# A change to a kernel

A Trainium2 kernel in Tile. Each change is traced through the code before it is run; then its result is given, and at the end why.

## The reference

~~~python
import math
import jax, jax.numpy as jnp
from jax import lax
import numpy as np
D_MODEL = 1024
BATCH = 1
SEQ = 2048
DEPTH = 1
CHUNK = 64
D_MIX = D_MODEL
D_SSM = D_MIX // 2
D_ATT = D_MIX - D_SSM
SSM_GROUP = 16
N_SSM_GROUPS = D_SSM // SSM_GROUP
SSM_STATE = 64
HEAD_DIM = 64
N_HEADS = D_ATT // HEAD_DIM
LEFT_CHUNKS = 8
BAND = (LEFT_CHUNKS + 1) * CHUNK
MAX_REL = 128
D_FF = -(-8 * D_MODEL // (3 * 256)) * 256
D_IN = D_SSM + 3 * D_ATT
EPS = 1e-6
DT_MIN = 1e-3
DT_MAX = 1e-1
kernel_name = "hymba_s5_chunked_attention_block"
def rmsnorm(x, g):
    xf = x.astype(jnp.float32)
    y = xf * lax.rsqrt(jnp.mean(xf * xf, axis=-1, keepdims=True) + EPS)
    return (y * g.astype(jnp.float32)).astype(x.dtype)
def s5_mixer(u, lam_re, lam_im, log_dt, b_re, b_im, c_re, c_im, d_skip, w_glu, b_glu):
    bsz, seq, _ = u.shape
    f32 = jnp.float32
    uf = u.astype(f32).reshape(bsz, seq, N_SSM_GROUPS, SSM_GROUP)
    lam = lax.complex(lam_re.astype(f32), lam_im.astype(f32))
    dt = jnp.exp(log_dt.astype(f32))[:, None]
    lam_bar = jnp.exp(lam * dt)
    b_mat = lax.complex(b_re.astype(f32), b_im.astype(f32))
    b_bar = ((lam_bar - 1.0) / lam)[..., None] * b_mat
    bu = jnp.einsum('bsgh,gph->bsgp', uf.astype(jnp.complex64), b_bar)
    a = jnp.broadcast_to(lam_bar, bu.shape)
    def combine(left, right):
        a_l, b_l = left
        a_r, b_r = right
        return a_r * a_l, a_r * b_l + b_r
    _, states = lax.associative_scan(combine, (a, bu), axis=1)
    c_mat = lax.complex(c_re.astype(f32), c_im.astype(f32))
    y = jnp.einsum('bsgp,ghp->bsgh', states, c_mat).real + d_skip.astype(f32) * uf
    y = jax.nn.gelu(y.reshape(bsz, seq, D_SSM))
    y = y * jax.nn.sigmoid(y @ w_glu.astype(f32) + b_glu.astype(f32))
    return y.astype(u.dtype)
def chunked_attention(q, k, v, rel_bias):
    bsz, seq, _ = q.shape
    n_chunks = seq // CHUNK
    shp = (bsz, n_chunks, CHUNK, N_HEADS, HEAD_DIM)
    qc, kc, vc = q.reshape(shp), k.reshape(shp), v.reshape(shp)
    pad = ((0, 0), (LEFT_CHUNKS, 0), (0, 0), (0, 0), (0, 0))
    kp, vp = jnp.pad(kc, pad), jnp.pad(vc, pad)
    kb = jnp.concatenate([kp[:, j:j + n_chunks] for j in range(LEFT_CHUNKS + 1)], axis=2)
    vb = jnp.concatenate([vp[:, j:j + n_chunks] for j in range(LEFT_CHUNKS + 1)], axis=2)
    key_chunk = jnp.arange(n_chunks)[:, None] - LEFT_CHUNKS + (jnp.arange(BAND) // CHUNK)[None, :]
    valid = key_chunk >= 0
    rel = jnp.arange(BAND)[None, :] - LEFT_CHUNKS * CHUNK - jnp.arange(CHUNK)[:, None]
    idx = jnp.clip(rel, -MAX_REL, MAX_REL) + MAX_REL
    bias = rel_bias.astype(jnp.float32)[:, idx]
    scores = jnp.einsum('bnqhd,bnkhd->bhnqk', qc, kb).astype(jnp.float32) / math.sqrt(HEAD_DIM)
    scores = scores + bias[None, :, None, :, :]
    scores = jnp.where(valid[None, None, :, None, :], scores, -1e30)
    probs = jax.nn.softmax(scores, axis=-1)
    out = jnp.einsum('bhnqk,bnkhd->bnqhd', probs.astype(v.dtype), vb)
    return out.reshape(bsz, seq, D_ATT)
def setup_inputs(seed: int = 0) -> dict:
    key = jax.random.key(seed)
    ks = jax.random.split(key, 24)
    f32 = jnp.float32
    L, G, P, H = DEPTH, N_SSM_GROUPS, SSM_STATE, SSM_GROUP
    def nrm(k, shape, scale):
        return jax.random.normal(k, shape, f32) * scale
    def gain(k, n):
        return 1.0 + 0.05 * jax.random.normal(k, (L, n), f32)
    lam_re = -0.5 + 0.01 * jax.random.normal(ks[3], (L, G, P), f32)
    lam_im = math.pi * jnp.arange(P, dtype=f32)[None, None, :] + 0.01 * jax.random.normal(ks[4], (L, G, P), f32)
    log_dt = jax.random.uniform(ks[5], (L, G), f32, math.log(DT_MIN), math.log(DT_MAX))
    return {
        "x": jax.random.normal(ks[0], (BATCH, SEQ, D_MODEL), f32),
        "norm_mix_g": gain(ks[1], D_MODEL),
        "w_in": nrm(ks[2], (L, D_MODEL, D_IN), D_MODEL ** -0.5),
        "ssm_lam_re": lam_re,
        "ssm_lam_im": lam_im,
        "ssm_log_dt": log_dt,
        "ssm_b_re": nrm(ks[6], (L, G, P, H), (2.0 * H) ** -0.5),
        "ssm_b_im": nrm(ks[7], (L, G, P, H), (2.0 * H) ** -0.5),
        "ssm_c_re": nrm(ks[8], (L, G, H, P), (2.0 * P) ** -0.5),
        "ssm_c_im": nrm(ks[9], (L, G, H, P), (2.0 * P) ** -0.5),
        "ssm_d": nrm(ks[10], (L, G, H), 1.0),
        "ssm_w_glu": nrm(ks[11], (L, D_SSM, D_SSM), D_SSM ** -0.5),
        "ssm_b_glu": nrm(ks[12], (L, D_SSM), 0.02),
        "attn_rel_bias": nrm(ks[13], (L, N_HEADS, 2 * MAX_REL + 1), 0.5),
        "norm_ssm_out_g": gain(ks[14], D_SSM),
        "norm_att_out_g": gain(ks[15], D_ATT),
        "w_out": nrm(ks[16], (L, D_MIX, D_MODEL), D_MIX ** -0.5),
        "norm_ffn_g": gain(ks[17], D_MODEL),
        "w_gate": nrm(ks[18], (L, D_MODEL, D_FF), D_MODEL ** -0.5),
        "w_up": nrm(ks[19], (L, D_MODEL, D_FF), D_MODEL ** -0.5),
        "w_down": nrm(ks[20], (L, D_FF, D_MODEL), D_FF ** -0.5),
        "norm_final_g": 1.0 + 0.05 * jax.random.normal(ks[21], (D_MODEL,), f32),
    }
def reference(x, norm_mix_g, w_in, ssm_lam_re, ssm_lam_im, ssm_log_dt, ssm_b_re, ssm_b_im,
              ssm_c_re, ssm_c_im, ssm_d, ssm_w_glu, ssm_b_glu, attn_rel_bias,
              norm_ssm_out_g, norm_att_out_g, w_out, norm_ffn_g, w_gate, w_up, w_down,
              norm_final_g):
    for l in range(DEPTH):
        h = rmsnorm(x, norm_mix_g[l])
        proj = h @ w_in[l]
        u_ssm = proj[..., :D_SSM]
        q = proj[..., D_SSM:D_SSM + D_ATT]
        k = proj[..., D_SSM + D_ATT:D_SSM + 2 * D_ATT]
        v = proj[..., D_SSM + 2 * D_ATT:]
        y_ssm = s5_mixer(u_ssm, ssm_lam_re[l], ssm_lam_im[l], ssm_log_dt[l], ssm_b_re[l], ssm_b_im[l],
                         ssm_c_re[l], ssm_c_im[l], ssm_d[l], ssm_w_glu[l], ssm_b_glu[l])
        y_att = chunked_attention(q, k, v, attn_rel_bias[l])
        mixed = jnp.concatenate([rmsnorm(y_ssm, norm_ssm_out_g[l]),
                                 rmsnorm(y_att, norm_att_out_g[l])], axis=-1)
        x = x + mixed @ w_out[l]
        h2 = rmsnorm(x, norm_ffn_g[l])
        x = x + (jax.nn.silu(h2 @ w_gate[l]) * (h2 @ w_up[l])) @ w_down[l]
    return rmsnorm(x, norm_final_g)
_drawn_inputs = setup_inputs
def setup_inputs(seed=0):
    import zlib
    import numpy as np
    out = dict(_drawn_inputs(seed))
    spreads = {}
    factors = {'ssm_lam_re': 200.0,
     'ssm_b_glu': 8.0,
     'ssm_lam_im': 35.184,
     'ssm_log_dt': 40.232,
     'ssm_b_re': 49.168,
     'ssm_b_im': 49.328,
     'ssm_c_re': 49.432,
     'ssm_c_im': 49.312}
    for name, (base, spread) in spreads.items():
        noise = np.random.default_rng([zlib.crc32(name.encode()), seed]).standard_normal(out[name].shape)
        drawn = base * np.exp(spread * noise) if base else spread * noise
        out[name] = __import__('jax').numpy.asarray(drawn.astype(out[name].dtype))
    for name, factor in factors.items():
        out[name] = (out[name] * factor).astype(out[name].dtype)
    return out
~~~

## The kernel

This version passes the check below. Parts that the changes do not touch are left out, as marked.

~~~python
import math
from contextlib import ExitStack
from itertools import chain, cycle, islice
import concourse.bass as bass
import concourse.tile as tile
from concourse import mybir
from concourse.masks import make_identity
F32 = mybir.dt.float32
F32R = mybir.dt.float32r
I32 = mybir.dt.int32
AF = mybir.ActivationFunctionType
ALU = mybir.AluOpType
AX = mybir.AxisListType
P = 128
SEQ, D = 2048, 1024
KT = D // P
DS = 512
# ... lines 18 to 23 left out
SB = 512
NSB = SEQ // SB
FF = 2816
NF = FF // P
HALF = 1024
EPS = 1e-6
LAG = 2
WB = 3
OPEN, GSTART = 119, 122
R1 = 13
SGB = 2
ON_POOL = 2, 5, 7
# ... lines 36 to 55 left out
F2 = NF // 2
# ... lines 57 to 60 left out
TAILF = 9, 10, 20, 21
class Ordered:
    def __init__(self, tc):
        self.tc = tc
    def matmul(self, *a, **b):
        return self.tc.keep_in_program_order(self.tc.nc.tensor.matmul(*a, **b))
    def transpose(self, *a, **b):
        return self.tc.keep_in_program_order(self.tc.nc.tensor.transpose(*a, **b))
class Pinned:
    def __init__(self, tc, eng):
        self.tc, self.eng = tc, eng
    def __getattr__(self, name):
        f = getattr(self.eng, name)
        return lambda *a, **b: self.tc.keep_in_program_order(f(*a, **b))
class K:
    def __init__(self, tc, io):
        self.tc, self.nc, self.io = tc, tc.nc, io
        self.n = 0
        self.te = Ordered(tc)
        self.ta = self.te if PINA else tc.nc.tensor
        self.V, self.A, self.Q = (Pinned(tc, e) for e in (tc.nc.vector, tc.nc.scalar, tc.nc.sync))
    def pk(self):
        return self.tc.alloc_tile_pool(name="pk", bufs=1, side="right", reuse_waits="tile")
    def t(self, pool, tag, shape, dt=F32, **kw):
        self.n += 1
        return pool.tile(list(shape), dt, tag=tag, name=f"{tag}_{self.n}", **kw)
def f32(ap):
    return ap.bitcast(F32)
def newton(k, pool, ps, n, w, V=None):
    V = V or k.nc.vector
    v, f, y, o = (k.t(pool, t, [P, w], bufs=2) for t in ("nv", "nf", "ny", "no"))
    V.tensor_scalar(v[:], ps, 1.0 / n, EPS, op0=ALU.mult, op1=ALU.add)
    V.tensor_copy(f[:], v[:].bitcast(I32))
    V.tensor_scalar(f[:], f[:], -0.5, 1597463007.0, op0=ALU.mult, op1=ALU.add)
    V.tensor_copy(y[:].bitcast(I32), f[:])
    V.tensor_scalar(v[:], v[:], -0.5, None, op0=ALU.mult)
    for a, b in ((y, o), (o, y), (y, o)):
        V.tensor_tensor(f[:], a[:], a[:], op=ALU.mult)
        V.tensor_tensor(f[:], f[:], v[:], op=ALU.mult)
        V.scalar_tensor_tensor(b[:], f[:], 1.5, a[:], op0=ALU.add, op1=ALU.mult)
    return o
def tok_sums(k, te, ps, c, sq):
    for i in range(4):
        te.matmul(ps[:, c + i : c + i + 1], sq[:, i * P : (i + 1) * P], k.ones[:], start=True, stop=True)
# ... lines 105 to 125 stand in the diff
    te.matmul(out, wlo, xhi, start=False, stop=last, **kw)
def split(k, hi, lo, raw, lo_eng=None, hi_eng=None):
    nc = k.nc
    (hi_eng or nc.scalar).copy(hi, raw)
    (lo_eng or nc.gpsimd).tensor_tensor(lo, raw, f32(hi), op=ALU.subtract)
def ssm_prologue(k, ident, S):
    tc, nc, io = k.tc, k.nc, k.io
    V = nc.vector
    with tc.tile_pool(name="pro", bufs=1) as p:
        lr, li, ld = (k.t(p, n, [P, NPR]) for n in ("lr", "li", "ld"))
        nc.gpsimd.dma_start(lr[:], io["lam_re"])
        nc.gpsimd.dma_start(li[:], io["lam_im"])
        nc.gpsimd.dma_start(ld[:], io["log_dt"])
        br, bi, cr, ci = (k.t(p, n, [P, NPR, CH]) for n in ("br", "bi", "cr", "ci"))
        nc.gpsimd.dma_start(br[:], io["b_re"])
        nc.gpsimd.dma_start(bi[:], io["b_im"])
        nc.gpsimd.dma_start(cr[:], io["c_re"])
        nc.gpsimd.dma_start(ci[:], io["c_im"])
        ddt = k.t(p, "ddt", [CH, NG])
        nc.gpsimd.dma_start(ddt[:], io["ssm_d"])
# ... lines 146 to 151 left out
        def ts(in0, s1, s2=None, op0=ALU.mult, op1=ALU.add):
            o = sm()
            if s2 is None:
# ... lines 155 to 229 left out
        def cmul(our, oui, xr, xi, yr, yi, shape, neg=False, eng=V, tag="cm"):
            n = math.prod(shape)
            w = 576 if eng is V else 64
            ops = (ALU.add, ALU.subtract) if neg else (ALU.subtract, ALU.add)
            def v(m):
                a = k.t(p, tag + m, [P, w])[:, :n]
                if len(shape) == 3:
                    return a.rearrange("p (a b c) -> p a b c", a=shape[0], b=shape[1])
                return a.rearrange("p (a b) -> p a b", a=shape[0])
            for out, op, y1, y2 in ((our, ops[0], yr, yi), (oui, ops[1], yi, yr)):
                t1, t2 = v("1"), v("2")
                eng.tensor_tensor(t1, xr, y1, op=ALU.mult)
                eng.tensor_tensor(t2, xi, y2, op=ALU.mult)
                eng.tensor_tensor(out, t1, t2, op=op)
        def transposes(pk, b_, wt):
            bst = k.t(pk, "bst", [P, 8, 2, NS], bufs=2)
            for q in range(4):
                ps = k.t(k.pro_psum, "pp", [P, 512])[:].rearrange("p (a b) -> p a b", a=4)
                for c in range(2):
                    k.te.transpose(ps[:, c, :], wt[c][:, q].rearrange("p j c -> p (j c)"), ident[:])
                nc.scalar.copy(bst[:, 2 * q : 2 * q + 2].rearrange("p g c n -> p c g n"), ps[:, :2].rearrange("p c (g n) -> p c g n", g=2))
# ... lines 251 to 262 left out
        def extend(tr, ti, base, n, **kw):
            def b(a):
                return a[:, :, base : base + 1].to_broadcast([P, NPR, n])
            o = 1 if tr.shape[2] == 9 else 0
            cmul(tr[:, :, base + 1 : base + 1 + n], ti[:, :, base + 1 : base + 1 + n],
                 tr[:, :, o : o + n], ti[:, :, o : o + n], b(tr), b(ti), [NPR, n], **kw)
# ... lines 269 to 281 left out
        def products(out, n, xr, xi, yr, yi, neg):
# ... lines 283 to 294 left out
        for b_ in range(4):
            qs = slice(4 * b_, 4 * b_ + 4)
            _, vt = pair(9)
            yield from products(vt, 9, pc(pr, qs, 9), pc(pi, qs, 9), cc(cr, qs, 9), cc(ci, qs, 9), True)
# ... lines 299 to 303 left out
        for b_ in range(4):
            qs = slice(4 * b_, 4 * b_ + 4)
            _, wt = pair(L)
            yield from products(wt, L, rc(pr, qs), rc(pi, qs), cc(bbr, qs, L), cc(bbi, qs, L), False)
            wts.append(wt)
        a8 = S["a8"]
        G, kw = nc.gpsimd, dict(eng=nc.gpsimd, tag="cp")
        G.tensor_copy(a8[:, 0, :, 0:1], pr[:, :, 8:9])
        G.tensor_copy(a8[:, 1, :, 0:1], pi[:, :, 8:9])
        for b_ in (0, 1, 3):
            extend(a8[:, 0], a8[:, 1], b_, b_ + 1, **kw)
        G.tensor_copy(a8[:, :, :, 8:9], a8[:, :, :, 7:8])
        for b_ in (0, 1, 3):
            extend(a8[:, 0, :, 8:], a8[:, 1, :, 8:], b_, b_ + 1, **kw)
        for n, e in enumerate((0, 7, 15)):
# ... lines 319 to 331 left out
        for b_ in range(4):
            vgs.append(k.t(pk, "vg", [P, 8, P], bufs=4))
            nc.sync.dma_start(vgs[b_][:], S["v"].rearrange("q g c n m -> (c n) (q g) m")[:, 8 * b_ : 8 * b_ + 8, :P])
        yield
        for b_ in range(4):
# ... lines 337 to 339 left out
            for g0 in (0, 4):
                ps = k.t(k.pro_psum, "pp", [P, 512])[:].rearrange("p (a b) -> p a b", a=4)
                for g in range(4):
                    k.te.matmul(ps[:CH, g, :], bb[:, 8 * b_ + g0 + g, :], vg[:, g0 + g, :], start=True, stop=True)
                nc.scalar.copy(kt[:, g0 : g0 + 4, :], ps[:CH])
# ... lines 345 to 351 left out
def u_phase(k, ident, S, aw, front):
    tc, nc, io = k.tc, k.nc, k.io
    with ExitStack() as cx:
        po = cx.enter_context(tc.tile_pool(name="uo", side="right", bufs=1, reuse_waits="tile"))
        p1 = cx.enter_context(tc.tile_pool(name="u1", side="right", bufs=1, reuse_waits="tile"))
        psum = cx.enter_context(tc.tile_pool(name="ups", bufs=6, space=bass.MemoryType.PSUM, reuse_waits="tile"))
# ... lines 358 to 361 left out
        te, V, A, Q = k.te, k.V, k.A, k.Q
# ... lines 363 to 368 left out
        def load(b):
            xts = [ring(q) for q in range(KT)]
            for q, xt in enumerate(xts):
                Q.dma_start(xt[:], io["xp"][q * P : (q + 1) * P, 2 * b : 2 * b + 2, :].rearrange("p j c -> p (j c)"))
            return xts
        def operands(b, xts, work=0, each=None):
            X[b] = []
            for q, xt in enumerate(xts):
                hi, lo = pair(b, q)
                A.copy(hi[:], xt[:])
                V.tensor_tensor(lo[:], xt[:], f32(hi[:]), op=ALU.subtract)
                X[b].append((hi, lo))
# ... lines 381 to 383 left out
        def first(each):
            X[0] = []
            for q in range(KT):
                if q % 4 == 0:
                    raw = k.t(aw, "w", [P, 4, 512], bufs=WB)
                xt = ring(q)
                nc.sync.dma_start(raw[:, q % 4], io["w_u"][q * P : (q + 1) * P, :])
                nc.sync.dma_start(xt[:], io["xp"][q * P : (q + 1) * P, :2, :].rearrange("p j c -> p (j c)"))
                nc.scalar.activation(wh[:, q, :], raw[:, q % 4], AF.Copy, scale=k.gm[:, q : q + 1])
                nc.vector.scalar_tensor_tensor(wl[:, q, :], raw[:, q % 4], k.gm[:, q : q + 1], f32(wh[:, q, :]),
                                               op0=ALU.mult, op1=ALU.subtract)
                hi, lo = pair(0, q)
                nc.scalar.copy(hi[:], xt[:])
                nc.vector.tensor_tensor(lo[:], xt[:], f32(hi[:]), op=ALU.subtract)
                X[0].append((hi, lo))
                each(q)
        def squares(b):
            ST[b] = ss = k.t(p1, "ss", [P, 4], bufs=4)
            for i in range(2):
                xn = k.t(aw, "w", [P, 2, D], bufs=WB)
                Q.dma_start(xn[:], io["x"].rearrange("(h p j) d -> j h p d", p=P, j=L)[2 * b + i].rearrange("h p d -> p h d"))
                for h in range(2):
                    A.activation(xn[:, h], xn[:, h], AF.Square, accum_out=ss[:, 2 * i + h : 2 * i + h + 1])
        def mm(b, f, ps, q):
            fs = slice(f * P, (f + 1) * P)
            mm3(te, ps[:], wh[:, q, fs], wl[:, q, fs], X[b][q][0][:], X[b][q][1][:], q == 0, q == KT - 1)
        def sums(b):
            ST[b] = newton(k, p1, ST[b][:], D, 4, V)
        def spread_(b):
            ps = k.t(psum2, "pp", [P, 512])
            spread(k, te, ps, ST[b], 0)
            pbs[b] = pb = k.t(p1, "pb", [P, 512], bufs=3)
            A.copy(pb[:], ps[:])
            A.copy(rsn[:, 2 * b : 2 * b + 2, :], pb[:].rearrange("p (j c) -> p j c", j=2))
# ... lines 418 to 421 left out
        def group(b, f, roots=None):
            ps = k.t(psum, "ps", [P, 512])
            for q in range(KT):
                if q == 4 and roots is not None:
# ... lines 426 to 428 left out
        def evacs(b, pss):
            for f in range(4):
                evac(b, f, pss[f])
        pss = [k.t(psum, "ps", [P, 512]) for _ in range(4)]
        pro = ssm_prologue(k, ident, S)
        def do(n):
            for _ in range(n):
                next(pro)
        next(pro)
        first(lambda q: [mm(0, f, pss[f], q) for f in range(4)])
# ... lines 439 to 442 left out
        evacs(0, pss)
        with tc.high_priority(offset=-LATER):
            next(pro)
# ... lines 446 to 466 left out
    next(pro)
    return pro
def ssm_unit(k, p, psum, S, b, eng):
# ... lines 470 to 488 left out
    X = k.t(p, "X", [P, 2, GP, NC])
    for q in range(GP):
        ps = k.t(psum, "pj", [P, 2, NC], bufs=2)
# ... lines 492 to 539 left out
    Y = k.t(p, "X", [P, GB, NC])
    for q in range(GP):
        ps = k.t(psum, "pj", [P, 2, NC], bufs=2)
# ... lines 543 to 552 left out
class Unit:
    def __init__(self, gen, n, s0, s1, pre=0, done=0, light=1):
        self.gen, self.n, self.s0, self.s1, self.pre, self.done = gen, n, s0, s1, pre, done
        self.room = lambda a, b: sum(light if s % 4 == LPH else 1 for s in range(a, b))
# ... lines 557 to 568 left out
def att_phase(k, ident, S):
    tc, nc, io = k.tc, k.nc, k.io
    with ExitStack() as cx:
        aw = tc.alloc_tile_pool(name="aw", reuse_waits="tile", bufs=1, side="right")
        hT, vts, qk, keep = {}, {}, {}, {}
        def load_w(sb, n):
            w = k.t(aw, "w", [P, 2, 1024], F32R, bufs=WB)
            if sb == 0:
                raw = k.t(aw, "raw", [P, 1024], bufs=2)
# ... lines 578 to 587 left out
        def hT_unit(sb, q0=0, q1=KT):
# ... lines 589 to 591 left out
            V, A, Q = (k.V, k.A, k.Q) if sb == 0 else (nc.vector, nc.scalar, nc.sync)
# ... lines 593 to 615 left out
        def qk_unit(sb, pr):
# ... lines 617 to 628 left out
            pss = []
# ... lines 630 to 737 left out
        def pv_head(st):
# ... lines 739 to 743 left out
            if hh == 1:
                rs = k.t(aa, "rs", [P, 2, 4], bufs=2)
# ... lines 746 to 760 left out
        def pv_scale(st):
            sb, pr, _, _ = st
            ya, rb = yas[sb, pr], rbs.pop((sb, pr))
            pb = k.t(psum, "pj", [P, 512], bufs=2)
# ... lines 765 to 792 left out
        aa = cx.enter_context(tc.tile_pool(name="aa", reuse_waits="tile", bufs=1))
        sp = tc.alloc_tile_pool(name="ssm", reuse_waits="tile", bufs=1)
        psum = cx.enter_context(tc.tile_pool(name="aps", bufs=1, space=bass.MemoryType.PSUM, reuse_waits="tile"))
        psum2 = cx.enter_context(tc.tile_pool(name="aps2", bufs=1, space=bass.MemoryType.PSUM, reuse_waits="tile"))
        units = []
        for sb in range(NSB):
            g0 = sb * 32
            C = CUT if sb < NSB - 1 else CUTL
            if sb > 0:
                if DB:
                    units.append(Unit(hT_unit(sb, 0, DB), 2 + DB, g0 + HTA[0], g0 + HTA[1], 2))
                units += [Unit(hT_unit(sb, DB), 2 + KT - DB, g0 + HTS[0], g0 + HTS[1], HTP), Unit(qk_unit(sb, 0), QK_N, g0 + C[0], g0 + C[1], 3, light=LIGHT)]
            units.append(Unit(v_unit(sb, 0), V_N, g0 + C[1], g0 + C[2], 2, light=LIGHT) if sb else Unit(v0, V_N, *V0, done=1))
# ... lines 806 to 808 left out
        for b in range(NG // GB):
            units.append(Unit(ssm_unit(k, sp, psum, S, b, k.ssm_eng), SSM_N, 2 + int(SW * b), 2 + int(SW * (b + 1)), light=SL))
        N = len(steps)
        for s in range(N + LAG + 2):
# ... lines 813 to 818 left out
            for o in ORDER:
                if o == "s" and s < N:
                    scores(steps[s])
                elif o == "t" and LAG <= s < N + LAG:
                    transp(steps[s - LAG])
                elif o == "p" and LAG + 1 <= s < N + LAG + 1 and steps[s - LAG - 1][3] == 3:
                    pv_head(steps[s - LAG - 1])
                elif o == "p" and s >= LAG + 2 and steps[s - LAG - 2][2:] == (1, 3):
                    pv_scale(steps[s - LAG - 2])
                elif o == "f":
# ... lines 829 to 833 left out
def mix_phase(k, S, bank):
    tc, nc, io = k.tc, k.nc, k.io
    te = k.te
    with ExitStack() as cx:
        rx = ExitStack()
        my = rx.enter_context(tc.tile_pool(name="my", reuse_waits="tile", bufs=1, side="right"))
        mz = rx.enter_context(tc.tile_pool(name="mz", reuse_waits="tile", bufs=1, side="right"))
        gs, ga, bg = (k.t(mz, n, [P, 4]) for n in ("gs", "ga", "bg"))
        nc.sync.dma_start(gs[:], io["g_ssm"])
        nc.sync.dma_start(ga[:], io["g_att"])
        nc.sync.dma_start(bg[:], io["b_glu"])
        BIG = ("big", [P, 1024])
        W, Wg = {}, {}
        def load_wg():
            for q in range(4):
                wgh, wgl = Wg[q] = k.t(my, f"wgh{q}", [P, DS], F32R), k.t(my, f"wgl{q}", [P, DS], F32R)
                raw = k.t(mz, "sg", [P, DS], bufs=SGB)
                nc.sync.dma_start(raw[:], io["w_glu"][q * P : (q + 1) * P, :])
                split(k, wgh[:], wgl[:], raw[:], nc.vector)
        def load_wo(n, pool, tag, **kw):
            raw = k.t(pool, tag, [P, 1024], **kw)
            nc.sync.dma_start(raw[:], io["w_out"][QS[n] * P : (QS[n] + 1) * P, :])
            return raw
        def split_wo(raws):
            for n, q in enumerate(QS):
                W[q] = k.t(mx, f"woh{q}", [P, D], F32R), k.t(mx, f"wol{q}", [P, D], F32R)
                raw = raws[n] if n < len(raws) else load_wo(n, wr, "xt")
                split(k, W[q][0][:], W[q][1][:], raw[:], nc.vector if n % 2 else nc.gpsimd)
        def squares(src):
            sq = k.t(mz, "sq", [P, SB], bufs=2)
            for f in range(4):
                if f == 0:
                    nc.scalar.activation(sq[:], src[f], AF.Square)
                else:
                    t = k.t(mz, "sg", [P, SB], bufs=SGB)
                    nc.scalar.activation(t[:], src[f], AF.Square)
                    (nc.gpsimd if f == 2 else nc.vector).tensor_tensor(sq[:], sq[:], t[:], op=ALU.add)
            return sq
# ... lines 872 to 874 left out
        def load(sb, one=False):
# ... lines 876 to 887 left out
            for f in range(4):
                gh, gl = k.t(my, f"gh{f}", [P, SB], F32R), k.t(my, f"gl{f}", [P, SB], F32R)
                split(k, gh[:], gl[:], b.ys[f], nc.vector)
                b.g.append((gh, gl))
# ... lines 892 to 897 left out
        def glu(b, bank, late=False):
            def by8(a):
                return a.rearrange("p (a b) -> p a b", a=L)
            for f in range(4):
                ps = bank()
                cs = slice(f * P, (f + 1) * P)
                for q in range(4):
                    mm3(te, ps[:, :512], Wg[q][0][:, cs], Wg[q][1][:, cs], b.g[q][0][:], b.g[q][1][:], q == 0, q == 3)
# ... lines 906 to 913 left out
                else:
                    sg = k.t(mz, "sg", [P, SB], bufs=SGB)
                    nc.scalar.activation(sg[:], ps[:, :512], AF.Sigmoid, bias=bg[:, f : f + 1])
                    nc.vector.tensor_tensor(b.ys[f], b.ys[f], sg[:], op=ALU.mult)
                yield
            b.sqs = squares(b.ys)
        def rstd1(b, c, ps):
            tok_sums(k, te, ps, 0, b.sqs if c else b.sqa)
            with tc.high_priority():
                b.o[c] = newton(k, mz, ps[:, :4], DS, 4)
        def rstd2(b, c, pb):
            for f, (y, g) in enumerate(zip((b.ya, b.ys)[c], (ga, gs)[c : c + 1] * 4)):
                nc.vector.scalar_tensor_tensor(y, y, g[:, f : f + 1], pb, op0=ALU.mult, op1=ALU.mult)
        def big():
            return k.t(psum, *BIG)
        def norm(b, n):
            ps = big()
            pcs = [ps[:, 512 * c : 512 * c + 512] for c in range(2)]
            if n:
                for c in range(2):
                    spread(k, te, pcs[c], b.o[c], 0)
            for c in range(2):
                (rstd2 if n else rstd1)(b, c, pcs[c])
        def mixed(b, c):
            for n, (q, y) in enumerate(zip(QS[4 * c : 4 * c + 4], (b.ya, b.ys)[c])):
                mt = k.t(mx, f"m{q}", [P, 2, SB], F32R)
                mh, ml = b.m[q] = mt[:, 0], mt[:, 1]
                split(k, mh, ml, y, nc.gpsimd if n % 2 else nc.vector)
        def w_out(sb, b, i):
            ts = slice(sb * SB, (sb + 1) * SB)
            if i == 0:
                b.sa = k.t(k.mf, "sa", [P, SB], bufs=2)
# ... lines 946 to 948 left out
            nc.sync.dma_start(xv, io["xt"][rows, ts].rearrange("(q p) t -> p q t", p=P))
            ps = k.t(psum, *BIG)
            for n, c in ((n, c) for m in range(2) for c in range(2) for n in range(4 * m, 4 * m + 4)):
# ... lines 952 to 954 left out
                for q in QS[n : n + 1]:
                    mm3(te, ps[:, c * 512 : (c + 1) * 512], W[q][0][:, fc], W[q][1][:, fc], b.m[q][0], b.m[q][1], n == 0, n == 7)
            nc.vector.tensor_tensor(xt[:], xt[:], ps[:], op=ALU.add)
            nc.sync.dma_start(S["x1"][rows, ts].rearrange("(q p) t -> p q t", p=P), xv)
            if i == 0:
                nc.scalar.activation(b.sa[:], xt[:, :512], AF.Square)
                nc.scalar.activation(xt[:, 512:], xt[:, 512:], AF.Square)
            else:
                nc.scalar.activation(xt[:], xt[:], AF.Square)
                nc.gpsimd.tensor_tensor(b.sa[:], b.sa[:], xt[:, :512], op=ALU.add)
            nc.gpsimd.tensor_tensor(b.sa[:], b.sa[:], xt[:, 512:], op=ALU.add)
# ... lines 966 to 983 left out
        wr = rx.enter_context(tc.tile_pool(name="wr", reuse_waits="tile", bufs=2, side="right"))
# ... lines 985 to 989 left out
        for n, _ in enumerate(glu(b, bank, True)):
            if n == RA1:
                rstd1(b, 0, bank())
            if n == RA2:
                pb = bank()
                spread(k, te, pb, b.o[0], 0)
                rstd2(b, 0, pb[:])
# ... lines 997 to 1000 left out
        def bk():
            nonlocal psum
            psum = k.psum
            return bank() if psum is None else big()
        for n, _ in enumerate(glu(nxt, bk, True)):
# ... lines 1006 to 1008 left out
        psum, mx = k.psum, k.mx
# ... lines 1010 to 1015 left out
        for sb in range(NSB):
# ... lines 1017 to 1019 left out
            if sb == 0:
                held = [w_out(0, b, 2 * n) for n in range(2)]
                next(held[0])
                ps = big()
                spread(k, te, ps[:, :512], b.o[1], 0)
# ... lines 1025 to 1027 left out
                next(held[1])
            else:
                mixed(b, 1)
            for n in range(4):
# ... lines 1032 to 1036 left out
                else:
                    next(held[n])
                if n in (0, 1) and xr:
                    next(xr)
                if n in (1, 2) and sb + 1 < NSB:
                    norm(nxt, n - 1)
                for _ in range(PRE0.get((sb, n), 0)):
                    next(pre)
                if (sb, n) == (NSB - 1, 1):
                    rx.close()
                    k.ga1 = tc.alloc_tile_pool(name="ga1", reuse_waits="tile", bufs=1, side="right")
                    k.gr = tc.alloc_tile_pool(name="gr", reuse_waits="tile", bufs=2, side="right")
                    wr = cx.enter_context(tc.tile_pool(name="wr2", reuse_waits="tile", bufs=2, side="right"))
                    k.hT = build(k, S, 0, k.ga1, EARLY)
            if sb < NSB - 1:
                xr = rstd_steps(k, te, psum, k.mf, BIG, b.sa[:], D, S["rsn"][:, sb * SB : (sb + 1) * SB])
            if sb == 1:
                pre = pre_steps(k, S, 0, pre_tiles().__next__, True)
            k.last = b.sa[:]
            b = nxt
B11, B21, T2, T1, T3, B22, T4 = range(7)
EARLY, LATE = (B11, T1, T2, B21, T3), (B22, T4)
# ... lines 1059 to 1068 left out
def weight_steps(k, S, tile, tile1):
    nc = k.nc
    V = nc.vector
# ... lines 1072 to 1074 left out
    def load(f):
        st[f] = []
        for r, c in ((0, 0), (0, 1), (F2, 0), (F2, 1)):
            a = tile()
            nc.sync.dma_start(a[:], k.io["w_down"][(f + r) * P : (f + r + 1) * P, c * 512 : (c + 1) * 512])
            st[f].append(a)
    def first(f):
# ... lines 1082 to 1089 left out
        st[f].append(s1)
# ... lines 1091 to 1096 left out
    for m, f in enumerate(TAILF):
        k.Q.dma_start(S["wt"][m], k.io["w_down"][f * P : (f + 1) * P, :])
    yield from in_turn(F2, load, first, second)
def pre_steps(k, S, hf, tile, deep, tile1=None):
    nc = k.nc
    V = nc.vector
    t0 = hf * HALF
    st = {}
    def put(q, n, b):
        nc.sync.dma_start(S["hc"][hf, n, :, q], b)
    def load(q):
        st[q] = []
        for r, c in ((0, 0), (0, 1), (4, 0), (4, 1)):
            b = tile()[:]
            ts = slice(t0 + c * 512, t0 + c * 512 + 512)
            nc.sync.dma_start(b, S["x1"][(q + r) * P : (q + r + 1) * P, ts])
            st[q].append((b, q + r, ts))
    def first(q):
        for b, r, ts in st[q]:
# ... lines 1116 to 1120 left out
        V.tensor_tensor(t, b12, b11, op=ALU.subtract)
        put(q, T1, t)
        V.tensor_tensor(b12, b22, b12, op=ALU.subtract)
        put(q, T3, b12)
        st[q].append(t)
    def second(q):
        b11, b12, b21, b22, t = st.pop(q)
        V.tensor_tensor(b22, b22, t, op=ALU.subtract)
        put(q, T2, b22)
        V.tensor_tensor(b21, b21, b22, op=ALU.subtract)
# ... lines 1131 to 1139 left out
def build(k, S, hf, pool, ns):
    hT = {}
    for n in ns:
        hi, lo = hT[n] = tuple(k.t(pool, f"{m}{n}", [P, 4, 512], F32R) for m in ("hi", "lo"))
        with k.tc.high_priority():
            for q in range(4) if hf == 0 else (slice(0, 4),):
                k.nc.sync.dma_start(f32(lo[:, q]), S["hc"][hf, n, :, q])
        for q in range(4):
            split(k, hi[:, q], lo[:, q], f32(lo[:, q]), k.nc.vector)
    return hT
def gate_up_phase(k, S):
    tc, nc, io = k.tc, k.nc, k.io
    V, te = nc.vector, k.te
    with ExitStack() as cx:
        ga = cx.enter_context(tc.tile_pool(name="ga", reuse_waits="tile", bufs=1, side="right"))
        gp = cx.enter_context(tc.tile_pool(name="gp", reuse_waits="tile", bufs=4))
        g2 = cx.enter_context(tc.tile_pool(name="g2", reuse_waits="tile", bufs=2))
        gb = cx.enter_context(tc.tile_pool(name="gb", reuse_waits="tile", bufs=1))
        psum = {n: cx.enter_context(tc.tile_pool(name=f"gps{n}", bufs=b, space=bass.MemoryType.PSUM, reuse_waits="tile")) for n, b in (("W", 2), ("X", 3), ("Y", 3))}
        def bank(n):
            return k.t(psum[n], n, [P, 512])
        xr = rstd_steps(k, te, psum["X"], k.mf, ("X", [P, 512]), k.last, D, S["rsn"][:, (NSB - 1) * SB :])
        raws = cycle((k.gr,) * 2 + (g2,) * 2)
        class Proj:
            def __init__(self, hT, w, f, post):
                self.hT, self.post = hT, post
                r0, r1 = (k.t(next(raws), "raw", [P, 1024]) for _ in range(2))
                nc.sync.dma_start(r0[:], w[f])
                nc.sync.dma_start(r1[:], w[f + F2])
                self.a11, self.a12, a21, self.a22 = r0[:, :512], r0[:, 512:], r1[:, :512], r1[:, 512:]
                def s(x, y, op):
                    o = k.t(gb, "S", [P, 512], bufs=SB_)
                    V.tensor_tensor(o[:], x, y, op=op)
                    return o[:]
                self.s1 = s(a21, self.a22, ALU.add)
                self.s2 = s(self.s1, self.a11, ALU.subtract)
                self.s3 = s(self.a11, a21, ALU.subtract)
                self.s4 = s(self.a12, self.s2, ALU.subtract)
            def product(self, n, raw, ps, first):
                c = k.t(gb, "c", [P, 2, 512], F32R, bufs=CB_)
                split(k, c[:, 0], c[:, 1], raw)
                hi, lo = self.hT[n]
                for q in range(4):
                    cs = slice(q * P, (q + 1) * P)
                    mm3(te, ps[:], c[:, 0, cs], c[:, 1, cs], hi[:, q], lo[:, q], first and q == 0, q == 3, skip_group_check=True)
            def keep(self, ps):
                u = k.t(gb, "u", [P, 512], bufs=4)
                nc.scalar.copy(u[:], ps[:])
                return u
            def add(self, u, ps, r, c):
                V.tensor_tensor(u[:], u[:], ps[:], op=ALU.add)
                self.post(u, r, c)
# ... lines 1192 to 1205 left out
            def three(self):
# ... lines 1207 to 1209 left out
                self.post(self.x, 1, 0)
        before = None
        tiles = (lambda: k.t(gp, "px", [P, 512])), (lambda: k.t(gb, "S", [P, 512], bufs=SB_))
        pre = chain(pre_steps(k, S, 1, tiles[0], False, tiles[1]), weight_steps(k, S, *tiles))
        for hf in range(2):
            hT = build(k, S, 1, k.ga1, EARLY) if hf else k.hT
            hT.update(build(k, S, hf, ga, LATE))
            for f in range(F2):
                gs = {}
                def gt():
                    return k.t(gb, "g", [P, 512], bufs=GB_)
                def gate(u, r, c, gs=gs):
                    g = gs[r, c] = gt()
                    nc.scalar.activation(g[:], u[:], AF.Silu)
                def up(u, r, c, gs=gs, hf=hf, f=f):
                    g = gs[r, c]
                    V.tensor_tensor(g[:], g[:], u[:], op=ALU.mult)
                    if hf and f + r * F2 in TAILF:
                        nc.sync.dma_start(S["h"][TAILF.index(f + r * F2), :, c * 512 : (c + 1) * 512], g[:])
                        return
                    def put(n, b):
                        nc.sync.dma_start(S["hq"][hf, f, n], b[:])
                    if (r, c) == (0, 0):
                        put(B11, g)
                    elif (r, c) == (1, 1):
                        put(B22, g)
                    elif (r, c) == (0, 1):
                        t1, t2 = gt(), gt()
                        V.tensor_tensor(t1[:], g[:], gs[0, 0][:], op=ALU.subtract)
                        put(T1, t1)
                        V.tensor_tensor(t2[:], gs[1, 1][:], t1[:], op=ALU.subtract)
                        put(T2, t2)
                        V.tensor_tensor(g[:], gs[1, 1][:], g[:], op=ALU.subtract)
                        put(T3, g)
                        gs["t2"] = t2
                    else:
                        put(B21, g)
                        t4 = gt()
                        V.tensor_tensor(t4[:], g[:], gs["t2"][:], op=ALU.subtract)
                        put(T4, t4)
                for w, post in (("w_gate", gate), ("w_up", up)):
                    p = Proj(hT, io[w], f, post)
                    p.one()
                    if before:
                        before.three()
                    p.two()
                    before = p
                    if hf or f > 1:
                        next(pre, None)
                if hf == 0 and f < 2:
                    next(xr)
        before.three()
    k.gr.release()
    k.ga1.release()
def down_phase(k, S):
    tc, nc, io = k.tc, k.nc, k.io
    V, te = nc.vector, k.te
    with ExitStack() as cx:
        fa = cx.enter_context(tc.tile_pool(name="fa", reuse_waits="tile", bufs=1))
        a0, r1, r2, a1 = (cx.enter_context(tc.tile_pool(name=n, reuse_waits="tile", bufs=b, side="right")) for n, b in (("a0", 1), ("r1", 4), ("r2", 6), ("a1", 1)))
        ring = cycle((r1,) * 4 + (r2,) * 6)
        dx, dy = (cx.enter_context(tc.tile_pool(name=n, bufs=4, space=bass.MemoryType.PSUM, reuse_waits="tile")) for n in ("dx", "dy"))
        def bank(pool):
            return k.t(pool, "ps", [P, 512])
        def operand(src, lo_eng, early=False):
            g, n = src.shape[0], src.shape[2]
            t = k.t(next(ring), "hd", [P, 2 * DG * 512], F32R)
# ... lines 1277 to 1279 left out
            split(k, hi, lo, f32(lo), lo_eng)
            return hi, lo
        def group(hf, f0, g, acc, early):
# ... lines 1283 to 1285 left out
            for n, on_x, first, r, c in ((B11, 1, 1, 0, 0), (T1, 0, 1, 1, 1), (T2, 1, 0, 0, 1), (B22, 0, 0, 0, 1), (T3, 1, 0, 1, 1), (B21, 0, 1, 0, 0), (T4, 1, 0, 1, 0)):
                h = operand(S["hq"][hf, fs, n], V, early and n in (B11, T1))
                w = operand(S["wc"][fs, n], V if early else None, early and n in (B11, T1))
                if f0 == 0 and n != B22 and (r, c) not in loaded:
                    loaded.append((r, c))
                    load_acc(hf, acc, r, c)
                if not on_x and first:
                    y = [bank(dy) for _ in range(4)]
                for i, ps in enumerate(x if on_x else y):
                    for f in range(g):
                        ic = slice(i * P, (i + 1) * P)
                        mm3(te, ps[:], w[0][:, f, ic], w[1][:, f, ic], h[0][:, f], h[1][:, f], first == 1 and f == 0, f == g - 1, skip_group_check=True)
                    a = acc[i + 4 * r][:, c * 512 : (c + 1) * 512]
                    V.tensor_tensor(a, a, ps[:], op=ALU.add)
        def load_acc(hf, acc, r, c):
            if not acc:
                acc += [k.t((a0, a1)[hf], f"acc{i}", [P, HALF]) for i in range(KT)]
            for i in range(4 * r, 4 * r + 4):
                nc.sync.dma_start(acc[i][:, c * 512 : (c + 1) * 512], S["x1"][i * P : (i + 1) * P, hf * HALF + c * 512 : hf * HALF + (c + 1) * 512])
        def down(hs, ds, tiles, acc, t0, tn, end, mid=None):
            pss = [bank(dy if tiles[0] else dx) for _ in tiles]
            ts = slice(t0, t0 + tn)
            for n, ((hh, hl), (dh, dl)) in enumerate(zip(hs, ds)):
                if n == 2 and mid:
                    mid()
                for i, ps in zip(tiles, pss):
                    ic = slice(i * P, (i + 1) * P)
                    mm3(te, ps[:, :tn], dh[:, 0, ic], dl[:, 0, ic], hh[:, 0, ts], hl[:, 0, ts], n == 0, n == len(hs) - 1)
            for i, ps in zip(tiles, pss):
# ... lines 1315 to 1347 stand in the diff
            acc = []
            f0 = 0
            for n, g in enumerate(DGROUPS[hf]):
                group(hf, f0, g, acc, (hf, n) == (0, 0))
                f0 += g
                if n in (0, 1):
                    for e in ends:
                        (e.sums, e.products)[n]()
            if hf == 0:
                ends = [End(hf, acc, t, 512) for t in (0, 512)]
                for e in ends:
                    for i in range(KT):
                        e.square(i)
# ... lines 1361 to 1369 stand in the diff
        last.sums()
        last.products()
def block_kernel(tc, io, phases="pusamf"):
    nc = tc.nc
    k = K(tc, io)
    k.ssm_eng, k.wlo_eng = nc.gpsimd, nc.vector
    with ExitStack() as cx:
        dram = cx.enter_context(tc.tile_pool(name="dram", bufs=1, space=bass.MemoryType.DRAM))
        cp = cx.enter_context(tc.tile_pool(name="const", bufs=1))
        k.t(cx.enter_context(tc.tile_pool(name="edge", bufs=1, side="right")), "edge", [P, 56])
        def pp():
            return tc.tile_pool(name="psum", bufs=4, space=bass.MemoryType.PSUM, reuse_waits="tile")
        S = {
            "u": k.t(dram, "u", [DS, L, NC]), "y": k.t(dram, "y", [DS, L, NC]),
            "ya": k.t(dram, "ya_s", [NSB, DS, SB]), "x1": k.t(dram, "x1", [D, SEQ]),
            "k": k.t(dram, "ks", [2, H, P, SB]), "nbm": k.t(dram, "nbms", [H, P, 640]), "nb": k.t(dram, "nbs", [H, 768]),
            "bst": k.t(dram, "bsts", [4, P, 8 * P]), "v": k.t(dram, "vs", [NPR, 2, 2, NS, 9 * CH]),
            "hc": k.t(dram, "hc", [2, 7, P, 4, 512]), "h": k.t(dram, "hs", [4, P, HALF]), "ws": k.t(dram, "wss", [12, P, 2, 1024]),
            "hq": k.t(dram, "hq", [2, F2, 7, P, 512]), "wc": k.t(dram, "wc", [F2, 7, P, 512]), "wt": k.t(dram, "wt", [4, P, HALF]),
            "bb": k.t(dram, "bbs", [NPR, 2, 2, NS, CH]), "kt": k.t(dram, "kts", [CH, NG, 2, P]),
        }
        k.psum = None
# ... lines 1392 to 1395 left out
        k.ones = k.t(cp, "ones", [P, 1])
        nc.vector.memset(k.ones[:], 1.0)
        k.gm, k.gf, k.go = (k.t(cp, n, [P, KT]) for n in ("g_mix", "g_ffn", "g_final"))
        for n, g in (("g_mix", k.gm), ("g_ffn", k.gf), ("g_final", k.go)):
            nc.sync.dma_start(g[:], io[n])
        S["rsn"] = k.t(cp, "rsn", [P, SEQ])
        with tc.tile_pool(name="nbp", bufs=1) as p:
            nbt = k.t(p, "nbt", [H, 768])
            nc.sync.dma_start(nbt[:], io["rel_bias"])
            nc.vector.tensor_scalar(nbt[:], nbt[:], -1.0, None, op0=ALU.mult)
            nc.sync.dma_start(S["nb"][:], nbt[:])
        with tc.tile_pool(name="powers", bufs=1) as p:
# ... lines 1408 to 1410 left out
        with tc.tile_pool(name="mf", reuse_waits="tile", bufs=1) as mf:
            with pp() as psum, tc.tile_pool(name="mx", reuse_waits="tile", bufs=1) as mx:
                k.psum, k.mf, k.mx = psum, mf, mx
# ... lines 1414 to 1418 left out
def layout(inputs):
# ... lines 1420 to 1425 left out
    def blocks(v, r, c):
        v = v.reshape(v.shape[0] // r, r // P, P, -1, c).transpose(0, 3, 2, 1, 4)
        return v.reshape(-1, P, r // P * c)
    r = {
        "x": a["x"][0], "xt": a["x"][0].T, "xp": a["x"][0].reshape(NC, L, D).transpose(2, 1, 0), "w_u": a["w_in"][0][:, :DS],
        "w_qk": blocks(a["w_in"][0][:, DS : 3 * DS], D, P), "w_v": blocks(a["w_in"][0][:, 3 * DS :], D // 2, 256), "w_glu": a["ssm_w_glu"][0], "w_out": a["w_out"][0],
        "w_gate": blocks(a["w_gate"][0], D, P), "w_up": blocks(a["w_up"][0], D, P), "w_down": a["w_down"][0],
# ... lines 1433 to 1442 left out
def kernel(**inputs):
# ... lines 1444 to 1447 left out
    arrays, io = {}, {}
    for name, a in layout(inputs).items():
        arrays[f"in_{name}"] = a
        io[name] = nc.dram_tensor(f"in_{name}", a.shape, mybir.dt.from_np(a.dtype), kind="ExternalInput").ap()
    io["out"] = nc.dram_tensor("out", (D, SEQ), F32, kind="ExternalOutput").ap()
    with tile.TileContext(nc) as tc:
        block_kernel(tc, io)
    r = run_bass_kernel_spmd(nc, [arrays], core_ids=[0])
    return np.ascontiguousarray(r.results[0]["out"].T)[None]
~~~

## The check

Each version is built for the chip and then run in the instruction-level simulator with its race detector on. The run must end, and the outputs must be finite and agree with the reference within bounds. A version can fail by a data race, a semaphore race, a deadlock, NaN or inf, wrong values, a read of memory that it has not written, or a refusal by the build. The simulator fills memory that was never written with NaN and refuses most reads of bytes that still belong to an earlier tile. Tile gives a tile its slot at its first write; tiles of one tag take their slots in the order in which the code first writes them, while other ready work may be reordered; a deadlock over slots is found when the kernel is built.

## Change 1, to the kernel above

~~~diff
--- before.py
+++ after.py
@@ -105,21 +105,24 @@
 def spread(k, te, pb, o, c):
     for i in range(4):
         te.transpose(pb[:, i * P : (i + 1) * P], o[:, c + i : c + i + 1].to_broadcast([P, P]), k.ident[:])
-def rstd_steps(k, te, psum, pool, tag, sq, n, out, then=None, **kw):
-    nt = out.shape[-1] // P
+def rstd_steps(k, te, psum, pool, tag, sq, n, out, then=None, nt=None, **kw):
+    nt = nt or out.shape[-1] // P
     ps = k.t(psum, *tag, **kw)
     sqs = sq if isinstance(sq, list) else [sq]
-    for i in range(nt):
-        for m, sq in enumerate(sqs):
-            te.matmul(ps[:, i : i + 1], sq[:, i * P : (i + 1) * P], k.ones[:], start=m == 0, stop=m == len(sqs) - 1)
+    for m, sq in enumerate(sqs):
+        for i in range(nt):
+            te.matmul(ps[:, i : i + 1], sq[:, i * P : (i + 1) * P], k.ones[:], start=m == 0, stop=m == len(sqs) - 1, skip_group_check=True)
     with k.tc.high_priority():
         o = newton(k, pool, ps[:, :nt], n, nt)
     yield
     pb = k.t(then or psum, *tag, **kw)
     for i in range(nt):
         te.transpose(pb[:, i * P : (i + 1) * P], o[:, i : i + 1].to_broadcast([P, P]), k.ident[:])
-    k.nc.scalar.copy(out, pb[:, : nt * P])
-    yield
+    if out is None:
+        yield pb[:, : nt * P]
+    else:
+        k.nc.scalar.copy(out, pb[:, : nt * P])
+        yield out
 def mm3(te, out, whi, wlo, xhi, xlo, first, last, **kw):
     te.matmul(out, whi, xhi, start=first, stop=False, **kw)
     te.matmul(out, whi, xlo, start=False, stop=False, **kw)
@@ -1315,33 +1318,40 @@
                 V.tensor_tensor(acc[i][:, ts], acc[i][:, ts], ps[:, :tn], op=ALU.add)
                 end.square(i)
         class End:
-            def __init__(self, hf, acc, t0, tn):
+            def __init__(self, hf, acc, t0, tn, last=False):
+                self.last, self.on_pool = last, () if hf else ON_POOL
                 self.acc, self.n, self.ts, self.out = acc, tn, slice(t0, t0 + tn), slice(hf * HALF + t0, hf * HALF + t0 + tn)
                 self.sa, self.then = [], dx if hf else None
             def square(self, i):
-                n, m = self.n, (i + 1) % 2 if self.n <= 256 and i > 1 else 0
-                if i == 0 or i == 1 and n <= 256:
-                    self.sa.append(k.t(fa, "sb", [P, 256]) if i else k.t(k.mf, "sa", [P, 512], bufs=2))
-                    nc.scalar.activation(self.sa[i][:, :n], self.acc[i][:, self.ts], AF.Square)
+                n, v = self.n, self.acc[i][:, self.ts]
+                if i == 0:
+                    self.sa.append(k.t(k.mf, "sa", [P, 512], bufs=2)[:, :n])
+                    nc.scalar.activation(self.sa[0], v, AF.Square)
+                elif self.last and i > 3:
+                    if i % 2 == 0:
+                        self.sq = k.t(fa, "sg", [P, 512], bufs=2)
+                    t = self.sq[:, i % 2 * n : i % 2 * n + n]
+                    nc.scalar.activation(t, v, AF.Square)
+                    self.sa.append(t)
                 else:
                     t = k.t(fa, "sg", [P, 512], bufs=2)
-                    nc.scalar.activation(t[:, :n], self.acc[i][:, self.ts], AF.Square)
-                    (nc.gpsimd if m else nc.vector).tensor_tensor(self.sa[m][:, :n], self.sa[m][:, :n], t[:, :n], op=ALU.add)
+                    nc.scalar.activation(t[:, :n], v, AF.Square)
+                    V.tensor_tensor(self.sa[0], self.sa[0], t[:, :n], op=ALU.add)
             def sums(self):
-                self.rs = k.t(fa, "rs", [P, 512])
-                self.r = rstd_steps(k, k.te, dy, fa, ("ps", [P, 512]), self.sa, D, self.rs[:, : self.n], self.then)
+                rs = None if self.last else k.t(fa, "rs", [P, 512])[:, : self.n]
+                self.r = rstd_steps(k, k.te, dy, fa, ("ps", [P, 512]), self.sa, D, rs, self.then, self.n // P)
                 next(self.r)
-                for i in ON_POOL:
+                for i in self.on_pool:
                     v = self.acc[i][:, self.ts]
                     nc.scalar.activation(v, v, AF.Copy, scale=k.go[:, i : i + 1])
             def products(self):
-                next(self.r)
+                rs = next(self.r)
                 for i, a in enumerate(self.acc):
                     v = a[:, self.ts]
-                    if i in ON_POOL:
-                        nc.gpsimd.tensor_tensor(v, v, self.rs[:, : self.n], op=ALU.mult)
+                    if i in self.on_pool:
+                        nc.gpsimd.tensor_tensor(v, v, rs, op=ALU.mult)
                     else:
-                        nc.vector.scalar_tensor_tensor(v, v, k.go[:, i : i + 1], self.rs[:, : self.n], op0=ALU.mult, op1=ALU.mult)
+                        nc.vector.scalar_tensor_tensor(v, v, k.go[:, i : i + 1], rs, op0=ALU.mult, op1=ALU.mult)
                     nc.sync.dma_start(io["out"][i * P : (i + 1) * P, self.out], a[:, self.ts])
         ends = []
         for hf in range(2):
@@ -1361,9 +1371,9 @@
         hs, ds = zip(*((operand(S["h"][m : m + 1], V), operand(S["wt"][m : m + 1], None)) for m in range(4)))
         last = None
         for t0, tn in TAIL:
-            e = End(1, acc, t0, tn)
-            for i in (0, 4):
-                down(hs, ds, range(i, i + 4), acc, t0, tn, e, last and i and last.products)
+            e = End(1, acc, t0, tn, t0 + tn == HALF)
+            for i, n in ((0, 4), (4, 3), (7, 1)) if e.last else ((0, 4), (4, 4)):
+                down(hs, ds, range(i, i + n), acc, t0, tn, e, last and i == 4 and last.products)
                 if last and i == 0:
                     last.sums()
             last = e
~~~

### Trace

1. The diff in order.
- `rstd_steps` gains `nt=None`. Its loops swap to `for m` outside and `for i` inside, and the matmul gains `skip_group_check=True`. All columns `ps[:, i:i+1]` lie in one PSUM tile.
- The end of `rstd_steps` either yields the PSUM view `pb[:, : nt * P]` (when `out is None`) or copies to `out` and yields it.
- `End.__init__` gains `last` and `on_pool`, which is empty for hf=1.
- `End.square` drops tag "sb" and the second accumulator. For the last End, i=4..7 go into halves of two "sg" tiles, each appended to `sa`.
- `End.sums` uses `rs=None` for the last End and otherwise an SBUF "rs" slice; `End.products` takes `rs` from `next(self.r)`. The multiplies read `rs`.
- The tail loop splits tiles 4..7 into 4..6 and 7 for the last End, and `mid` is passed at `i == 4`.

2. Do other callers of `rstd_steps` still work? The mix phase passes `b.sa[:]` and the gate-up phase passes `k.last`, both access patterns, so `sqs` has one entry. They pass no `nt`, so `nt = out.shape[-1] // P`, which is 4 for a 512-wide slice of `S["rsn"]`. With one m, every matmul has start=True and stop=True, in the order i=0..3 as before. Each column is written once and nothing accumulates. The second yield now carries `out`, which those callers discard. This closes.

3. What does `square` put in `sa`? At i=0 it appends the "sa" tile sliced to `[:, :n]` and squares tile 0 into it. For hf=0, and for hf=1 Ends that are not last, i=1..7 go through "sg" and are added on VectorE into `sa[0]`, so one entry results.
For the last End, i=1,2,3 are added into `sa[0]`. At i=4 a new "sg" tile A takes columns 0..n-1. At i=5 `self.sq` is still A and columns n..2n-1 are taken. At i=6 tile B is made, and i=7 fills its second half. `sa` then has five entries: the sum of squares of tiles 0..3, then tiles 4, 5, 6 and 7. The second half ends at 2n, inside 512 only when n is at most 256.

4. Slots of "sg" with two buffers: i=2 and i=3 take slots that their VectorE adds release. A waits for i=2's tile and B for i=3's, and neither add depends on A or B. Both are then read by the `sums` matmuls, with no further "sg" tile first written before those reads. No cycle arises.

5. The last End's width. `TAIL` stands in left-out lines. The printed code bounds it: 2n must fit 512 for the halves, and n is a multiple of 128 for `self.n // P` to cover it. So n is 128 or 256. The removed accumulator was `k.t(fa, "sb", [P, 256])`, a width that fits n=256. The swapped loops differ from the old order only when nt exceeds 1, and the added `skip_group_check=True` is meaningful where several groups stand open in one bank, which again needs nt above 1. Both point to n=256, nt=2. The exact value is not printed.

6. Does the swapped order still accumulate five entries into each column? The instruction list with nt=2:
- m=0, i=0: start=True into column 0.
- m=0, i=1: start=True into column 1.
- m=1..4: start=False, columns 0 and 1 alternately.

Both columns belong to one [P, 512] fp32 tile, which is 2 KiB, one bank. The Trainium skill's PSUM page says that a matmul with `first_mm` clears the written bits, not the data, of the whole 2 KiB bank over the quadrants that it writes. Each of these outputs covers 128 partitions, hence all four quadrants.

By hand: after m=0, i=0, column 0 holds the tiles 0..3 sum and its bit is set. At m=0, i=1 the start clears all bits of the bank, column 0's included, then sets column 1's bit. At m=1, i=0, column 0's bit is clear, so the matmul overwrites it with tile 4's sum and sets the bit. At m=1, i=1, column 1's bit is set, so tile 4 adds correctly. m=2..4 add correctly to both. The end state is column 0 with tiles 4..7 only and column 1 with all eight.

The old order ran every m for column 0 before column 1's start, so the clear came after column 0 was complete. The swap removes that, and `skip_group_check=True` silences the group check rather than restoring the bits.

7. What follows numerically? `newton` computes the mean as column/D plus EPS. For the 128 tokens of column 0, about half of the squares are missing, so the reciprocal root is about 1.4 times too large, and `products` multiplies all eight tiles of those tokens by it. The numbers stay finite, since the remaining sums are positive. An error near 40 % in 128 of 2048 tokens reaches `io["out"]`. With n=128 there would be one column and no second start, and the sums would be whole.

8. Is the PSUM operand legal in `products`? For the last End `rs` is `pb` in PSUM. `on_pool` is `()` because hf=1, so the `nc.gpsimd.tensor_tensor` branch is never taken, and GpSimd does not touch PSUM. VectorE's `scalar_tensor_tensor(v, v, k.go, rs, ...)` has `v` in SBUF and one tensor from PSUM, within the limit of one PSUM input. The transposes write all 256 columns of `pb` before the read, and Tile sees those accesses. This closes.

9. PSUM slots in the tail. `down` chooses `dx` for tiles starting at 0 and `dy` otherwise. The last End takes four `dx` banks, then three `dy`, then one `dy`. The previous End's `sums` takes a `dy` bank between, released after `newton` reads it on VectorE, which does not wait on later PE work. Its `products` runs as `mid` at n==2 of the i=4 call and takes a `dx` bank already drained by VectorE adds. For `i == 7` mid is False, so no second `next` is made on an exhausted generator. No cycle shows.

10. hf=0 Ends: `on_pool` is `ON_POOL`, and "rs" is first written by the copy inside `products`, e0's copy and reads preceding e1's. `then` is None, so `pb` comes from `dy`. `self.n // P` is 4. This closes.

11. Weighing: slots, engines and the PSUM read all hold. The one fault is step 6: interleaved starts in one bank erase column 0's written bit, and the next matmul overwrites its first partial sum on every schedule, given a last tail width of 256. It raises no error, so the forecast is finite wrong values in the first 128 tokens of the last tail block. The remaining doubt is the unprinted `TAIL`.

Verdict before the run: it gives wrong values (chance of passing: 9 in 100).

### Result

The version gave wrong values.

~~~text
output 0 (1, 2048, 1024): relative error 1.056e-01 (under 2e-2 is asked for); farthest at (0, 1810, 172): -6.016519546508789 for -4.0763258934021
~~~

## Trying a fix

Step 6 found this fault. Token 1810 lies in the last 256 tokens' first column, 1792 to 1919, and -6.0165 / -4.0763 = 1.476 fits its missing partial sum. A repair must start the bank once and keep the new order; `tok_sums` completes each column in one matmul and needs nothing.

~~~diff
--- before.py
+++ after.py
@@ -112,5 +112,5 @@
     for m, sq in enumerate(sqs):
         for i in range(nt):
-            te.matmul(ps[:, i : i + 1], sq[:, i * P : (i + 1) * P], k.ones[:], start=m == 0, stop=m == len(sqs) - 1, skip_group_check=True)
+            te.matmul(ps[:, i : i + 1], sq[:, i * P : (i + 1) * P], k.ones[:], start=m == 0 and i == 0, stop=m == len(sqs) - 1, skip_group_check=True)
     with k.tc.high_priority():
         o = newton(k, pool, ps[:, :nt], n, nt)
~~~

The first matmul clears the whole bank's bits. Each other column's first matmul then finds its bit clear and overwrites; all later ones add. The columns are disjoint, and `Ordered` keeps the start first in all printed callers. The new risk is that callers with one entry and four columns now rely on the same clear bits instead of their own starts. Tiles and slots are unchanged, so a pass is likely. Chance of passing: 92 in 100.

The patched version passed the check.

The pass confirms that one start for the bank is enough, also for callers with one entry and several columns; the patched version was not run on a chip. The patch cures the fault and gives up none of the change. "A repair must start the bank once" is too strong: a bank for each column would also keep the order. "The last 256 tokens" rests on the left-out `TAIL`. The printed code shows no other place to mend.

## Why change 1 failed

The rule is the Trainium skill's PSUM page, measured on trn2: a matmul with `first_mm` clears the written bits of its whole 2 KiB bank in the quadrants that it writes, and the next matmul without it overwrites wherever the bit is clear. A chip would give wrong sums without an error.

Before the change, `rstd_steps` ran every `m` for one column before the next column's start, so each clear came after the earlier columns were complete.

The trace in hindsight. The forecast was right. Step 6 decided it: the start of column 1 clears column 0's bit, "so the matmul overwrites it with tile 4's sum". Step 5 rested on the left-out `TAIL`, inferring n=256 from the halves and the removed [P, 256] tile. The result bears this out: with a last width of 128 the block would begin at token 1920, and 1810 would lie outside it. Step 7's factor of about 1.4 agrees in kind with the printed element. The patched version changes only the start flag and passes, so the doubts that steps 8 and 9 cleared, the PSUM operand and the tail's slots, hid no second fault.

To carry over. When loops around accumulating matmuls are reordered, list the starts per PSUM bank: a second start on the same quadrants, before an earlier column's group is finished, makes that column's next matmul overwrite, and `skip_group_check=True` does not prevent it.
